# A change to a kernel

A Trainium2 kernel in Tile. Each change is traced through the code before it is run; then its result is given, and at the end why.

## The inputs

From the reference program:

~~~python
D_MODEL = 1024
BATCH = 1
SEQ = 512
DEPTH = 1
HG_HEADS = 8
HG_DK = 128
HG_DV = 128
HG_WIDTH = HG_HEADS * HG_DK
HG_VWIDTH = HG_HEADS * HG_DV
HG_CHUNK = 64
NSA_HEADS = 16
NSA_KV = 4
NSA_GROUP = NSA_HEADS // NSA_KV
NSA_DH = 64
NSA_WIDTH = NSA_HEADS * NSA_DH
NSA_KVW = NSA_KV * NSA_DH
CMP_LEN = 32
CMP_STRIDE = 16
CMP_HIDDEN = 256
SEL_BLOCK = 64
SEL_TOPK = 16
WINDOW = 512
Q_BLOCK = 64
ROPE_THETA = 500000.0
ROPE_DIM = NSA_DH // 4
D_FF = 4 * D_MODEL
PLE_DIM = 256
EPS = 1e-6
NEG = -1e30
IN_SIZES = [HG_WIDTH, HG_WIDTH, HG_VWIDTH, HG_VWIDTH,
            NSA_WIDTH, 6 * NSA_KVW, 3 * NSA_HEADS,
            D_MODEL, D_MODEL]
N_IN = int(sum(IN_SIZES))
SPLIT_POINTS = [int(v) for v in np.cumsum(IN_SIZES)[:-1]]
kernel_name = "hybrid_hgrn2_nsa_sandwich_block"
_drawn_inputs = setup_inputs
def setup_inputs(seed: int = 0) -> dict:
    key = jax.random.key(seed)
    k = jax.random.split(key, 24)
    f32 = jnp.float32
    nrm = lambda kk, shape, sc: jax.random.normal(kk, shape, f32) * sc
    gain = lambda kk, n: 1.0 + 0.05 * jax.random.normal(kk, (DEPTH, n), f32)
    return {
        "x": nrm(k[0], (BATCH, SEQ, D_MODEL), 1.0),
        "p": nrm(k[1], (DEPTH, BATCH, SEQ, PLE_DIM), 1.0),
        "w_in": nrm(k[2], (DEPTH, D_MODEL, N_IN), D_MODEL ** -0.5),
        "w_branch_a": nrm(k[3], (DEPTH, HG_VWIDTH, D_MODEL), HG_VWIDTH ** -0.5),
        "w_branch_b": nrm(k[4], (DEPTH, NSA_WIDTH, D_MODEL), NSA_WIDTH ** -0.5),
        "w_out": nrm(k[5], (DEPTH, D_MODEL, D_MODEL), D_MODEL ** -0.5),
        "norm_pre_mix": gain(k[6], D_MODEL),
        "norm_post_mix": gain(k[7], D_MODEL),
        "norm_pre_mlp": gain(k[8], D_MODEL),
        "norm_post_mlp": gain(k[9], D_MODEL),
        "hg_lb_logits": nrm(k[10], (DEPTH + 1, HG_WIDTH), 0.5),
        "hg_gnorm": gain(k[11], HG_DV),
        "cmp_pe_k": nrm(k[12], (DEPTH, CMP_LEN, NSA_DH), 0.1),
        "cmp_pe_v": nrm(k[13], (DEPTH, CMP_LEN, NSA_DH), 0.1),
        "cmp_wk1": nrm(k[14], (DEPTH, CMP_LEN * NSA_DH, CMP_HIDDEN), (CMP_LEN * NSA_DH) ** -0.5),
        "cmp_wk2": nrm(k[15], (DEPTH, CMP_HIDDEN, NSA_DH), CMP_HIDDEN ** -0.5),
        "cmp_wv1": nrm(k[16], (DEPTH, CMP_LEN * NSA_DH, CMP_HIDDEN), (CMP_LEN * NSA_DH) ** -0.5),
        "cmp_wv2": nrm(k[17], (DEPTH, CMP_HIDDEN, NSA_DH), CMP_HIDDEN ** -0.5),
        "w_up": nrm(k[18], (DEPTH, D_MODEL, D_FF), D_MODEL ** -0.5),
        "w_down": nrm(k[19], (DEPTH, D_FF, D_MODEL), D_FF ** -0.5),
        "w_ple": nrm(k[20], (DEPTH, PLE_DIM, D_MODEL), PLE_DIM ** -0.5),
        "w_ple_gate": nrm(k[21], (DEPTH, D_MODEL, D_MODEL), D_MODEL ** -0.5),
        "norm_ple": gain(k[22], D_MODEL),
    }
def setup_inputs(seed=0):
    import zlib
    import numpy as np
    out = dict(_drawn_inputs(seed))
    spreads = {}
    factors = {'cmp_pe_k': 8.0}
    for name, (base, spread) in spreads.items():
        noise = np.random.default_rng([zlib.crc32(name.encode()), seed]).standard_normal(out[name].shape)
        drawn = base * np.exp(spread * noise) if base else spread * noise
        out[name] = jnp.asarray(drawn.astype(out[name].dtype))
    for name, factor in factors.items():
        out[name] = (out[name] * factor).astype(out[name].dtype)
    return out
~~~

## The kernel

This version passes the check below.

~~~python
from contextlib import ExitStack
import concourse.bass as bass
import concourse.tile as tile
from concourse import mybir
from concourse._compat import with_exitstack
import concourse._compat as _compat
def _warn_once_fixed(msg, *args, **kwargs):
    pass
_compat.warn_once_per_call_stack = _warn_once_fixed
_compat.log.warn_once_per_call_stack = _warn_once_fixed
try:
    import concourse.bass as _b
    _b.log.warn_once_per_call_stack = _warn_once_fixed
except Exception:
    pass
FT = mybir.dt.float32
FR = mybir.dt.float32r
BF = mybir.dt.bfloat16
U8 = mybir.dt.uint8
AF = mybir.ActivationFunctionType
OP = mybir.AluOpType
AX = mybir.AxisListType
PSUM = bass.MemoryType.PSUM
DRAM = bass.MemoryType.DRAM
T = 512
D = 1024
NT = 4
NK = 8
EPS = 1e-6
HG = 8
LEVELS = [1, 2, 4, 8, 16, 32, 64]
C_KC, C_VC, C_KS, C_VS, C_KW, C_VW = (5120 + 256 * i for i in range(6))
C_NQ, C_GATE, C_GA, C_GB = 4096, 6656, 6704, 7728
@with_exitstack
def hybrid_layer(ctx: ExitStack, tc: tile.TileContext, x, p, w_in, w_branch_a, w_branch_b, w_out,
                 norm_pre_mix, norm_post_mix, norm_pre_mlp, norm_post_mlp, hg_lb_logits, hg_gnorm,
                 cmp_pe_k, cmp_pe_v, cmp_wk1, cmp_wk2, cmp_wv1, cmp_wv2, w_up, w_down, w_ple,
                 w_ple_gate, norm_ple, c_ident, c_rope, c_masks, c_causal, c_cmask, out):
    nc = tc.nc
    pe, act, dve, pool, sp = nc.tensor, nc.scalar, nc.vector, nc.gpsimd, nc.sync
    x, p, out = x[0], p[0, 0], out[0]
    w_in, w_branch_a, w_branch_b, w_out = w_in[0], w_branch_a[0], w_branch_b[0], w_out[0]
    w_up, w_down, w_ple, w_ple_gate = w_up[0], w_down[0], w_ple[0], w_ple_gate[0]
    cmp_pe, cmp_w1, cmp_w2 = ((cmp_pe_k[0], cmp_pe_v[0]), (cmp_wk1[0], cmp_wv1[0]),
                              (cmp_wk2[0], cmp_wv2[0]))
    const = ctx.enter_context(tc.tile_pool(name="const", bufs=1))
    wpool = [tc.alloc_tile_pool(name="wts", bufs=3, side="right")]
    scr = ctx.enter_context(tc.tile_pool(name="scr", bufs=1, space=DRAM))
    def row_bcast(ap, n):
        return bass.AP(tensor=ap.tensor, offset=ap.offset, ap=[[0, 128], [1, n]])
    def k_rows(w, r0, nk, c0, n):
        return w[r0:r0 + nk * 128, c0:c0 + n].rearrange("(k p) c -> p k c", p=128)
    ident = const.tile([128, 128], FT, name="ident")
    identr = const.tile([128, 128], FR, name="identr")
    identb = const.tile([128, 128], BF, name="identb")
    half = const.tile([128, 4], FT, name="half")
    dve.memset(half, -0.5)
    def split(hi, lo, src, lo_eng=None):
        act.copy(hi, src)
        (lo_eng or dve).tensor_sub(lo, src, hi)
    rec, marks = [], []
    def mark(m, w=1.0):
        marks.append((m.ins, w + (marks[-1][1] if marks else 0.0)))
    def spread(scale=1.0):
        n = len(rec)
        for i, ins in enumerate(rec):
            pos = i / n * scale * marks[-1][1] if marks else 0
            after = next((a for a, w in marks if w >= pos), None)
            if after is not None and i:
                tc.add_manual_dep(ins, after.name, mybir.DependencyInfo(
                    mybir.DependencyClass.NoSync, mybir.DependencyReason.DATA), reason="spread")
        rec.clear()
        marks.clear()
    def mm3(ps, lh, ll, rh, rl, first, last):
        rec.append(pe.matmul(ps, lh, rh, start=first, stop=False).ins)
        pe.matmul(ps, lh, rl, start=False, stop=False)
        pe.matmul(ps, ll, rh, start=False, stop=last)
    lo_eng = [dve]
    wcount = [0]
    def weights(parts, shape):
        a, b = shape
        wts = wpool[wcount[0] % len(wpool)]
        wcount[0] += 1
        raw = wts.tile([128, 1024], FT, name="raw", tag="raw", bufs=2 if wts is wpool[0] else 1)[:, :a * b].rearrange(
            "p (a b) -> p a b", a=a)
        for src, (p0, p1), (a0, a1), (c0, c1) in parts:
            sp.dma_start(raw[p0:p1, a0:a1, c0:c1], src)
        hi = wts.tile([128, 1024], FR, name="whi", tag="whi")[:, :a * b].rearrange(
            "p (a b) -> p a b", a=a)
        lo = wts.tile([128, 1024], FR, name="wlo", tag="wlo")[:, :a * b].rearrange(
            "p (a b) -> p a b", a=a)
        split(hi, lo, raw, lo_eng[0])
        return hi, lo
    def w_simple(w, r0, nk, c0, n):
        return weights([(k_rows(w, r0, nk, c0, n), (0, 128), (0, nk), (0, n))], (nk, n))
    def job_t(w, c0, mov, psp, m=128):
        hi, lo = w_simple(w, 0, NK, c0, m)
        ps = psp.tile([128, 512], FT, name="ps", tag="main")
        for k in range(NK):
            mm3(ps[:m], hi[:, k], lo[:, k], mov[0][:, k], mov[1][:, k], k == 0, k == NK - 1)
        return ps
    def job_n(chunks, stat, psp, evac):
        for t in range(NT):
            ps = psp.tile([128, 512], FT, name="ps", tag="main")
            for k in range(NK):
                hi, lo = chunks[k // 4]
                s = slice(t * 128, t * 128 + 128)
                pe_first, pe_last = k == 0, k == NK - 1
                o = ps[:, :256]
                rec.append(pe.matmul(o, stat[0][:, k, s], hi[:, k % 4], start=pe_first, stop=False).ins)
                pe.matmul(o, stat[0][:, k, s], lo[:, k % 4], start=False, stop=False)
                pe.matmul(o, stat[1][:, k, s], hi[:, k % 4], start=False, stop=pe_last)
            evac(t, ps[:, :256])
    def n_chunks(w, cols):
        res = []
        for r in range(2):
            parts, c = [], 0
            for c0, n in cols:
                parts.append((k_rows(w, r * 512, 4, c0, n), (0, 128), (0, 4), (c, c + n)))
                c += n
            res.append(weights(parts, (4, c)))
        return res
    def rstd(dst, ss, eps, pool_):
        m = pool_.tile(list(ss.shape), FT, name="ms", tag="ms")
        dve.tensor_scalar(m, ss, 1.0 / D, eps, op0=OP.mult, op1=OP.add)
        pool.tensor_tensor(dst, m, half[:, :ss.shape[1]], op=OP.pow)
    def transpose4(psp, srcs, tag="tr"):
        ps = psp.tile([128, 512], FT, name="tr", tag=tag)
        for i, s in enumerate(srcs):
            pe.transpose(ps[:, i * 128:(i + 1) * 128], s, ident)
        return ps
    ut_pool = tc.alloc_tile_pool(name="ut", reuse_waits="tile", bufs=1)
    uh = ut_pool.tile([128, NK, 512], FR, name="uh")
    ul = ut_pool.tile([128, NK, 512], FR, name="ul")
    mainp = tc.alloc_tile_pool(name="mainp", reuse_waits="tile", bufs=2, space=PSUM)
    with tc.tile_pool(name="pre", reuse_waits="tile", bufs=2) as pre, \
            tc.tile_pool(name="prep", reuse_waits="tile", bufs=2, space=PSUM) as prep:
        xs = [pre.tile([128, D], FT, name="xt", bufs=4) for _ in range(NT)]
        wn = pre.tile([8, 128], FT, name="wn", bufs=1)
        wcol = pre.tile([128, 8], FT, name="wcol", bufs=1)
        sp.dma_start(xs[0], x[0:128])
        sp.dma_start(ident, c_ident)
        sp.dma_start(wn, norm_pre_mix[0].rearrange("(k c) -> k c", c=128))
        first_chunks = n_chunks(w_in, [(C_KS, 128), (C_VS, 128)])
        for t in range(1, NT):
            sp.dma_start(xs[t], x[t * 128:(t + 1) * 128])
        act.copy(identr, ident)
        dve.tensor_copy(identb, ident)
        pw_ = prep.tile([128, 512], FT, name="tr", tag="tr")
        pe.transpose(pw_[:, :8], wn, ident[:8, :8])
        dve.tensor_copy(wcol, pw_[:, :8])
        for t in range(NT):
            sq = pre.tile([128, D], FT, name="sq")
            ss = pre.tile([128, 1], FT, name="ss")
            rs = pre.tile([128, 1], FT, name="rs")
            act.activation(sq, xs[t], AF.Square, accum_out=ss)
            rstd(rs, ss, EPS, pre)
            un = pre.tile([128, D], FT, name="un")
            dve.tensor_scalar(un, xs[t], rs, None, op0=OP.mult)
            for g in range(2):
                ps = transpose4(prep, [un[:, (4 * g + i) * 128:(4 * g + i + 1) * 128] for i in range(4)])
                for i in range(4):
                    k = 4 * g + i
                    src, s = ps[:, i * 128:i * 128 + 128], slice(t * 128, t * 128 + 128)
                    act.activation(uh[:, k, s], src, AF.Copy, scale=wcol[:, k:k + 1])
                    dve.scalar_tensor_tensor(ul[:, k, s], src, wcol[:, k:k + 1], uh[:, k, s].bitcast(FT),
                                             op0=OP.mult, op1=OP.subtract)
    gA_d = scr.tile([8, 128, 512], FT, name="gA_d")
    gB_d = scr.tile([8, 128, 512], FT, name="gB_d")
    yh_d = scr.tile([128, 8, 512], FT, name="yh_d")
    yl_d = scr.tile([128, 8, 512], FT, name="yl_d")
    def gate_tanh(c0, dst, pl, m0, m1):
        for m in range(m0, m1):
            pb = job_t(w_in, c0 + m * 128, (uh, ul), mainp)
            tg = pl.tile([128, 512], FT, name="gt", tag="gt")
            act.activation(tg, pb, AF.Tanh, scale=0.5)
            act.dma_start(dst[m], tg)
    ns_keep = tc.alloc_tile_pool(name="nsk", reuse_waits="tile", bufs=1, side="right")
    bd = ns_keep.tile([128, 4, 64], FT, name="bd")
    pool.memset(bd, 0.0)
    vch = ns_keep.tile([128, 4, 128], FR, name="vch")
    gate = ns_keep.tile([128, NT, 48], FT, name="gate")
    cmask = ns_keep.tile([128, NT, 32], FT, name="cmask")
    sp.dma_start(cmask, c_cmask.rearrange("(t p) n -> p t n", p=128))
    valid = ns_keep.tile([128, NT], FT, name="valid")
    dve.memset(valid, 1.0)
    dve.tensor_scalar(valid[:, 0:1], cmask[:, 0, 0:1], 0.0, None, op0=OP.is_equal)
    rope = ns_keep.tile([128, NT, 32], FT, name="rope")
    sp.dma_start(rope, c_rope.rearrange("(t p) n -> p t n", p=128))
    causal = ns_keep.tile([128, 128], BF, name="causal")
    cf = ns_keep.tile([128, 128], FT, name="cf")
    sp.dma_start(cf, c_causal)
    dve.tensor_copy(causal, cf)
    cp = tc.alloc_tile_pool(name="cp", reuse_waits="tile", bufs=1)
    prp = tc.alloc_tile_pool(name="prp", reuse_waits="tile", bufs=2, space=PSUM)
    def main_ps():
        return mainp.tile([128, 512], FT, name="ps", tag="main")
    def cmp_ps():
        return prp.tile([128, 512], FT, name="cps", tag="cp")
    pets = []
    for b in range(2):
        pet = cp.tile([128, 16], FT, name=f"pet{b}")
        pen = cp.tile([16, 128], FT, name="pen")
        sp.dma_start(pen, cmp_pe[b].rearrange("(j two) d -> j (two d)", two=2))
        pp = cmp_ps()
        pe.transpose(pp[:, :16], pen, ident[:16, :16])
        act.copy(pet, pp[:, :16])
        pets.append(pet)
    def cmp_load(b):
        kcd = [cp.tile([128, 512], FT, name=f"kcd{g}", bufs=2) for g in range(4)]
        for gp in range(2):
            ps = job_t(w_in, (C_KC, C_VC)[b] + gp * 128, (uh, ul), mainp)
            for j in range(2):
                src = ps[j * 64:j * 64 + 64]
                act.copy(kcd[2 * gp + j][0:64], src)
                dve.tensor_copy(kcd[2 * gp + j][64:128, 0:511], src[:, 1:512])
        return kcd
    def cmp_core(b, kcd):
        pet = pets[b]
        ph = cmp_ps()
        for a in range(2):
            xh = cp.tile([128, 8, 4, 32], FR, name="xh", bufs=2)
            xl = cp.tile([128, 8, 4, 32], FR, name="xl", bufs=2)
            for g in range(4):
                xf = cp.tile([128, 8, 32], FT, name="xf", bufs=2)
                pool.memset(xf[:, :, 31:32], 0.0)
                kv = kcd[g].rearrange("p (n j two) -> p j n two", j=8, two=2)
                dve.tensor_add(xf[:, :, 0:31], kv[:, :, a:a + 31, 0],
                               pet[:, 8 * a:8 * a + 8, None].to_broadcast([128, 8, 31]))
                split(xh[:, :, g], xl[:, :, g], xf)
            for c in range(2):
                hi, lo = w_simple(cmp_w1[b], (2 * a + c) * 512, 4, 0, 256)
                for k in range(4):
                    J = 4 * c + k
                    mm3(ph[:, :256], xh[:, J].rearrange("p g n -> p (g n)"),
                        xl[:, J].rearrange("p g n -> p (g n)"), hi[:, k], lo[:, k],
                        a == 0 and J == 0, a == 1 and J == 7)
        return ph
    def cmp_out(b, ph):
        hx = cp.tile([128, 256], FT, name="hx")
        act.copy(hx, ph[:, :256])
        ht = cp.tile([128, 256], FT, name="ht")
        act.activation(ht, hx, AF.Square)
        dve.tensor_scalar(ht, ht, 0.044715, 1.0, op0=OP.mult, op1=OP.add)
        dve.tensor_mul(ht, ht, hx)
        act.activation(ht, ht, AF.Tanh, scale=0.7978845608028654)
        dve.scalar_tensor_tensor(ht, ht, 1.0, hx, op0=OP.add, op1=OP.mult)
        pt = cmp_ps()
        for i in range(2):
            pe.transpose(pt[:, i * 128:i * 128 + 128], ht[:, i * 128:i * 128 + 128], ident)
        hT = cp.tile([128, 2, 128], FT, name="hT")
        act.copy(hT, pt[:, :256].rearrange("p (a b) -> p a b", a=2))
        w2 = cp.tile([128, 2, 128], FT, name="w2")
        for i in range(2):
            sp.dma_start(w2[:, :, i * 64:i * 64 + 64],
                         cmp_w2[b].rearrange("(k p) c -> p k c", p=128))
        po = cmp_ps()
        if b == 0:
            for i in range(2):
                pe.matmul(po[:, :128], w2[:, i], hT[:, i], start=(i == 0), stop=(i == 1))
            pov = po[:, :128].rearrange("p (g n) -> p g n", g=4)
            for j in range(2):
                act.activation(bd[j * 64:j * 64 + 64, :, j * 32:j * 32 + 32],
                               pov[j * 64:j * 64 + 64], AF.Copy, scale=0.5)
        else:
            for g in range(4):
                for i in range(2):
                    pe.matmul(po[:32, g * 64:g * 64 + 64], hT[:, i, g * 32:g * 32 + 32],
                              w2[:, i, 0:64], start=(i == 0), stop=(i == 1))
            vc = cp.tile([32, 4, 64], FT, name="vc")
            act.activation(vc, po[:32, :256].rearrange("p (g d) -> p g d", g=4), AF.Copy, scale=0.5)
            for r in range(0, 128, 32):
                act.copy(vch[r:r + 32, :, 0:64], vc)
                dve.tensor_sub(vch[r:r + 32, :, 64:128], vc, vch[0:32, :, 0:64])
    def gate_job():
        pg = job_t(w_in, C_GATE, (uh, ul), mainp, m=48)
        gt = cp.tile([48, 512], FT, name="gt")
        act.activation(gt, pg[:48], AF.Tanh, scale=0.5)
        pp = cmp_ps()
        for t in range(NT):
            pe.transpose(pp[:, t * 48:t * 48 + 48], gt[:, t * 128:t * 128 + 128], ident[:48, :48])
        dve.tensor_scalar(gate, pp[:, :192].rearrange("p (t n) -> p t n", t=4), 1.0, None, op0=OP.add)
        dve.tensor_mul(gate[:, :, 0:16], gate[:, :, 0:16],
                       valid[:, :, None].to_broadcast([128, 4, 16]))
    ns = tc.alloc_tile_pool(name="ns", reuse_waits="tile", bufs=2, side="right")
    def rope_apply(xn, t, H):
        c = rope[:, t, None, 0:16].to_broadcast([128, H, 16])
        s1 = rope[:, t, None, 16:24].to_broadcast([128, H, 8])
        s2 = rope[:, t, None, 24:32].to_broadcast([128, H, 8])
        a = ns.tile([128, H, 16], FT, name="ra", tag=f"ra{H}")
        b = ns.tile([128, H, 16], FT, name="rb", tag=f"rb{H}")
        pool.tensor_mul(a, xn[:, :, 0:16], c)
        pool.tensor_mul(b[:, :, 0:8], xn[:, :, 8:16], s1)
        pool.tensor_mul(b[:, :, 8:16], xn[:, :, 0:8], s2)
        pool.tensor_add(a, a, b)
        return a
    trp = [prp, "tr"]
    def tr_r(srcs):
        ps = trp[0].tile([128, 512], FR, name="trr", tag=trp[1])
        for i, s in enumerate(srcs):
            pe.transpose(ps[:, i * 128:(i + 1) * 128], s, identr)
        return ps
    def kv_job(pr, ck, cv, kdst, vdst, chunks=None):
        KH, KL, V = [], [], vdst
        st = ns.tile([128, 2, NT, 2, 128], FR, name="stage", bufs=1)
        hn, ln = st[:, 0], st[:, 1]
        def evac(t, ps):
            kn = ns.tile([128, 2, 64], FT, name="knat")
            act.copy(kn, ps[:, 0:128].rearrange("p (g d) -> p g d", g=2))
            ra = rope_apply(kn, t, 2)
            dve.tensor_copy(kn[:, :, 0:16], ra)
            k2 = kn[:, :, None, :].to_broadcast([128, 2, 2, 64])
            h2 = hn[:, t].rearrange("p g (a d) -> p g a d", a=2)
            act.copy(h2, k2)
            dve.tensor_sub(ln[:, t].rearrange("p g (a d) -> p g a d", a=2), k2, h2)
            for j in range(2):
                s = ps[:, 128 + j * 64:192 + j * 64]
                split(V[j][:, t, 0:64], V[j][:, t, 64:128], s)
        job_n(chunks or n_chunks(w_in, [(ck + pr * 128, 128), (cv + pr * 128, 128)]),
              (uh, ul), mainp, evac)
        for j in range(2):
            for src, dst, e in ((hn, KH, 0), (ln, KL, 1)):
                ps = tr_r([src[:, t, j] for t in range(NT)])
                kt = kdst[2 * j + e]
                if e:
                    act.copy(kt, ps.bitcast(FT))
                else:
                    dve.tensor_copy(kt, ps)
                dst.append(kt)
        return KH, KL, V
    def q_job(g):
        return q_rest(*q_main(g))
    def q_main(g):
        qsn = ns.tile([128, NT, 4, 128], FR, name="stage", bufs=1)
        qn = ns.tile([128, NT, 256], FT, name="qn", bufs=1)
        def evac(t, ps):
            act.activation(qn[:, t], ps, AF.Copy, scale=0.125)
            q4 = qn[:, t].rearrange("p (h d) -> p h d", h=4)
            ra = rope_apply(q4, t, 4)
            act.copy(qsn[:, t, :, 0:16], ra)
            act.copy(qsn[:, t, :, 16:64], q4[:, :, 16:64])
            dve.tensor_sub(qsn[:, t, :, 64:80], ra, qsn[:, t, :, 0:16])
            dve.tensor_sub(qsn[:, t, :, 80:128], q4[:, :, 16:64], qsn[:, t, :, 16:64])
        job_n(n_chunks(w_in, [(C_NQ + g * 256, 256)]), (uh, ul), mainp, evac)
        return qsn, qn
    def q_rest(qsn, qn):
        qs = [ns.tile([128, 512], FR, name="qs", tag="qs", bufs=8) for _ in range(4)]
        for h in range(4):
            ps = tr_r([qsn[:, t, h] for t in range(NT)])
            if h % 2:
                act.copy(qs[h], ps.bitcast(FT))
            else:
                dve.tensor_copy(qs[h], ps)
        qt = []
        for i in range(2):
            ps = trp[0].tile([128, 512], FT, name="trq", tag=trp[1])
            for t in range(NT):
                pe.transpose(ps[:, t * 128:t * 128 + 128], qn[:, t, i * 128:i * 128 + 128], ident)
            qq = ns.tile([128, 512], FT, name="qt", bufs=2)
            act.copy(qq, ps)
            qt.append(qq)
        return qs, qt
    def cmp_soft(g, qt):
        pc = trp[0].tile([128, 512], FT, name="pc", tag=trp[1])
        for t in range(NT):
            for i in range(2):
                o = t * 128 + i * 64
                pe.matmul(pc[:, o:o + 64], qt[i][:, t * 128:t * 128 + 128], bd[:, g],
                          start=True, stop=True)
        sc = ns.tile([128, NT, 4, 32], FT, name="sc")
        dve.tensor_add(sc, pc.rearrange("p (t h n) -> p t h n", t=4, h=4),
                       cmask[:, :, None, :].to_broadcast([128, NT, 4, 32]))
        s3 = sc.rearrange("p t h n -> p (t h) n")
        mx = ns.tile([128, 16], FT, name="cmx")
        dve.tensor_reduce(mx, s3, axis=AX.X, op=OP.max)
        dve.tensor_sub(s3, s3, mx[:, :, None].to_broadcast([128, 16, 32]))
        act.activation(s3, s3, AF.Exp)
        sm = ns.tile([128, 16], FT, name="csm")
        dve.tensor_reduce(sm, s3, axis=AX.X, op=OP.add)
        rc = ns.tile([128, 16], FT, name="crc")
        dve.reciprocal(rc, sm)
        dve.tensor_mul(rc.rearrange("p (t h) -> p t h", t=4), rc.rearrange("p (t h) -> p t h", t=4),
                       gate[:, :, 4 * g:4 * g + 4])
        pool.tensor_mul(s3, s3, rc[:, :, None].to_broadcast([128, 16, 32]))
        return sc
    def cmp_probs(sc):
        chl = []
        for t in range(NT):
            pct = trp[0].tile([128, 512], FT, name="pct", tag=trp[1])
            for h in range(4):
                pe.transpose(pct[:32, h * 128:h * 128 + 128], sc[:, t, h], ident)
            if t % 2 == 0:
                chl.append(ns.tile([128, 512], FR, name="chl", bufs=4))
            o, c = t % 2 * 64, chl[-1]
            act.copy(c[o:o + 32], pct[:32])
            dve.tensor_sub(c[o + 32:o + 64], pct[:32], c[o:o + 32])
        return chl
    def attend(g, qs, chl, kvs):
        P2, j = divmod(g, 2)
        def scores(t, br):
            KH, KL, V = kvs[br]
            q, nk = slice(t * 128, t * 128 + 128), (t + 1) * 128
            Ps, sums = [], at.tile([128, 4], FT, name="sums", bufs=4)
            for h in range(4):
                ps = nsp.tile([128, 512], FT, name="ps_s", tag="sc")
                pe.matmul(ps[:, :nk], qs[h][:, q], KH[j][:, :nk], start=True, stop=False)
                pe.matmul(ps[:, :nk], qs[h][:, q], KL[j][:, :nk], start=False, stop=False)
                mark(pe.matmul(ps[:, nk - 128:nk], identb, causal, start=False, stop=True), nk / 512)
                nm = at.tile([128, 1], FT, name="nm", bufs=6)
                dve.tensor_reduce(nm, ps[:, :nk], axis=AX.X, op=OP.max, negate=True)
                pt = at.tile([128, 512], FT, name="P", bufs=8)
                act.activation(pt[:, :nk], ps[:, :nk], AF.Exp, bias=nm, accum_out=sums[:, h:h + 1])
                Ps.append(pt)
            r = at.tile([128, 4], FT, name="r", bufs=4)
            dve.reciprocal(r, sums)
            gi = 16 * (br + 1) + 4 * g
            dve.tensor_mul(r, r, gate[:, t, gi:gi + 4])
            for h in range(4):
                if h < 3:
                    dve.tensor_scalar(Ps[h][:, :nk], Ps[h][:, :nk], r[:, h:h + 1], None, op0=OP.mult)
                else:
                    act.activation(Ps[h][:, :nk], Ps[h][:, :nk], AF.Copy, scale=r[:, h:h + 1])
            return Ps
        def values(t, br, Ps, py):
            V = kvs[br][2]
            for kt in range(t + 1):
                ps = transpose4(nsp, [Ps[h][:, kt * 128:kt * 128 + 128] for h in range(4)])
                hi = at.tile([128, 512], FR, name="pth")
                lo = at.tile([128, 512], FR, name="ptl")
                split(hi, lo, ps)
                pe.matmul(py, V[j][:, kt], hi, start=(br == 0 and kt == 0), stop=False)
                mark(pe.matmul(py, V[j][:, kt], lo, start=False, stop=False), 1.0)
        def store(t, py):
            q = slice(t * 128, t * 128 + 128)
            a, b = slice(j * 64, j * 64 + 64), slice(64 - j * 64, 128 - j * 64)
            tmp = at.tile([128, 512], FT, name="ytmp", bufs=1)
            act.activation(tmp[a], py[b], AF.Copy, scale=0.5)
            dve.scalar_tensor_tensor(tmp[a], py[a], 0.5, tmp[a], op0=OP.mult, op1=OP.add)
            yh = at.tile([128, 512], FR, name="yh", bufs=1)
            yl = at.tile([128, 512], FR, name="yl", bufs=1)
            act.copy(yh[a], tmp[a])
            pool.tensor_sub(yl[a], tmp[a], yh[a])
            for e, d, o in ((act, yh_d, yh), (pool, yl_d, yl)):
                e.dma_start(d[a, 4 * P2:4 * P2 + 4, q],
                            o.bitcast(FT)[a].rearrange("p (h t) -> p h t", h=4))
        steps = [(t, br) for t in range(NT) for br in range(2)]
        pend = scores(*steps[0])
        yield True
        for i, (t, br) in enumerate(steps):
            nxt = scores(*steps[i + 1]) if i + 1 < len(steps) else None
            if br == 0:
                py = nsp.tile([128, 512], FT, name="py", tag="py")
            values(t, br, pend, py)
            pend = nxt
            if br:
                o = t % 2 * 64
                pe.matmul(py, vch[o:o + 64, g], chl[t // 2][o:o + 64], start=False, stop=True)
                store(t, py)
            yield True
    def together(*gens):
        live = list(gens)
        while live:
            live = [g for g in live if next(g, None) is not None]
    def ks_tiles():
        return [[ns.tile([128, 512], FR, name="kt", bufs=8) for _ in range(4)] for _ in range(2)]
    def kv_tiles(pl):
        return ([[pl.tile([128, 512], FR, name="kt", bufs=8) for _ in range(4)] for _ in range(2)],
                [[pl.tile([128, 4, 128], FR, name="V", bufs=4) for _ in range(2)] for _ in range(2)])
    kv_dst = [kv_tiles(ns)]
    def kv(pr, br, chunks=None):
        return kv_job(pr, (C_KS, C_KW)[br], (C_VS, C_VW)[br], kv_dst[pr][0][br], kv_dst[pr][1][br], chunks)
    gp = tc.alloc_tile_pool(name="gp", reuse_waits="tile", bufs=2)
    k0 = kv(0, 0, first_chunks)
    kcd = cmp_load(0)
    vcd = cmp_load(1)
    k1 = kv(0, 1)
    ph = cmp_core(0, kcd)
    gate_job()
    q0, qt0 = q_job(0)
    cmp_out(0, ph)
    ph = cmp_core(1, vcd)
    gate_tanh(C_GB, gB_d, gp, 0, 1)
    sc0 = cmp_soft(0, qt0)
    gate_tanh(C_GB, gB_d, gp, 1, 2)
    cmp_out(1, ph)
    c0 = cmp_probs(sc0)
    gate_tanh(C_GB, gB_d, gp, 2, 3)
    gp.release()
    cp.release()
    prp.release()
    kv2 = tc.alloc_tile_pool(name="kv2", reuse_waits="tile", bufs=1)
    kv_dst.append(kv_tiles(kv2))
    trp[:] = [mainp, "main"]
    nsp = tc.alloc_tile_pool(name="nsp", reuse_waits="tile", bufs=2, space=PSUM)
    at = gp = tc.alloc_tile_pool(name="at", reuse_waits="tile", bufs=2, side="right")
    lo_eng[0] = pool
    rec.clear()
    def advance(a, na, b=None, nb=0):
        for i in range(max(na, nb)):
            if i < na:
                next(a, None)
            if i < nb:
                next(b, None)
    a0 = attend(0, q0, c0, (k0, k1))
    advance(a0, 6)
    q1 = q_main(1)
    gate_tanh(C_GB, gB_d, gp, 3, 4)
    spread(1)
    q1, qt1 = q_rest(*q1)
    c1 = cmp_probs(cmp_soft(1, qt1))
    a1 = attend(1, q1, c1, (k0, k1))
    advance(a0, 4, a1, 6)
    kb = kv(1, 0)
    kb = kb, kv(1, 1)
    gate_tanh(C_GB, gB_d, gp, 4, 5)
    q2 = q_main(2)
    spread(1)
    q2, qt2 = q_rest(*q2)
    c2 = cmp_probs(cmp_soft(2, qt2))
    a2 = attend(2, q2, c2, kb)
    advance(a1, 4, a2, 6)
    gate_tanh(C_GB, gB_d, gp, 5, 6)
    gate_tanh(C_GB, gB_d, gp, 6, 7)
    q3 = q_main(3)
    spread(1)
    q3, qt3 = q_rest(*q3)
    c3 = cmp_probs(cmp_soft(3, qt3))
    a3 = attend(3, q3, c3, kb)
    advance(a2, 4, a3, 6)
    gate_tanh(C_GB, gB_d, gp, 7, 8)
    gate_tanh(C_GA, gA_d, gp, 0, 1)
    spread(1)
    advance(a3, 4)
    gate_tanh(C_GA, gA_d, gp, 1, 2)
    gate_tanh(C_GA, gA_d, gp, 2, 3)
    spread(1)
    lo_eng[0] = dve
    kv2.release()
    at.release()
    nsp.release()
    ns.release()
    ns_keep.release()
    yt_pool = tc.alloc_tile_pool(name="yt", reuse_waits="tile", bufs=1, side="right")
    yah = yt_pool.tile([128, 8, 512], FR, name="yah")
    yal = yt_pool.tile([128, 8, 512], FR, name="yal")
    hg = tc.alloc_tile_pool(name="hg", reuse_waits="tile", bufs=2)
    hgp = tc.alloc_tile_pool(name="hgp", reuse_waits="tile", bufs=3, space=PSUM)
    lbl = hg.tile([16, 128], FT, name="lbl", bufs=1)
    sp.dma_start(lbl, hg_lb_logits.rearrange("l (h c) -> (l h) c", c=128))
    lbp = hgp.tile([128, 512], FT, name="lbp", tag="misc")
    pe.transpose(lbp[:, :16], lbl, ident[:16, :16])
    lbt = hg.tile([128, 16], FT, name="lbt", bufs=1)
    dve.tensor_copy(lbt, lbp[:, :16])
    lbd = hg.tile([128, 8], FT, name="lbd", bufs=1)
    dve.tensor_sub(lbd, lbt[:, 0:8], lbt[:, 8:16])
    act.activation(lbd, lbd, AF.Tanh, scale=0.5)
    lba = hg.tile([128, 8], FT, name="lba", bufs=1)
    lbb = hg.tile([128, 8], FT, name="lbb", bufs=1)
    lbn = hg.tile([128, 8], FT, name="lbn", bufs=1)
    dve.tensor_scalar(lba, lbd, -0.25, 0.25, op0=OP.mult, op1=OP.add)
    dve.tensor_scalar(lbb, lbd, 0.25, 0.75, op0=OP.mult, op1=OP.add)
    dve.tensor_scalar(lbn, lba, -1.0, None, op0=OP.mult)
    masks = hg.tile([128, 448], U8, name="masks", bufs=1)
    maskf = wpool[0].tile([128, 1024], FT, name="raw", tag="raw", bufs=2)[:, :448]
    sp.dma_start(maskf, c_masks)
    dve.tensor_copy(masks, maskf)
    gnr = hg.tile([128, 128], FT, name="gnr", bufs=1)
    sp.dma_start(gnr, row_bcast(hg_gnorm, 128))
    dve.tensor_scalar(gnr, gnr, 0.5, None, op0=OP.mult)
    ATs = []
    for i in range(2):
        at = hg.tile([128, 4, 128], FT, name=f"at{i}", bufs=1)
        pool.memset(at, 0.0)
        ATs.append(at)
    def hgrn_main(pr):
        v = hg.tile([128, NT, 256], FT, name="v")
        job_n(n_chunks(w_in, [(2048 + pr * 256, 256)]), (uh, ul), mainp,
              lambda t, ps: act.copy(v[:, t], ps))
        g2 = hg.tile([128, NT, 256], FT, name="g2")
        def evac_g(t, ps):
            tg = hg.tile([128, 256], FT, name="tg")
            act.activation(tg, ps, AF.Tanh, scale=0.5)
            dve.scalar_tensor_tensor(tg, tg, 1.0, ps, op0=OP.add, op1=OP.mult)
            pool.tensor_mul(g2[:, t].rearrange("p (j c) -> p j c", j=2),
                            tg.rearrange("p (j c) -> p j c", j=2),
                            gnr[:, None, :].to_broadcast([128, 2, 128]))
        job_n(n_chunks(w_in, [(3072 + pr * 256, 256)]), (uh, ul), mainp, evac_g)
        heads = []
        for j in range(2):
            h = 2 * pr + j
            pf = job_t(w_in, 1024 + h * 128, (uh, ul), mainp)
            th = hg.tile([128, 512], FT, name="th")
            act.activation(th, pf, AF.Tanh, scale=0.5)
            f = hg.tile([128, 512], FT, name="f", bufs=4)
            dve.tensor_scalar(f, th, lba[:, h:h + 1], lbb[:, h:h + 1], op0=OP.mult, op1=OP.add)
            ks = hg.tile([128, 512], FT, name="ks", bufs=4)
            dve.tensor_scalar(ks, th, lbn[:, h:h + 1], lba[:, h:h + 1], op0=OP.mult, op1=OP.add)
            pq = job_t(w_in, h * 128, (uh, ul), mainp)
            tq = hg.tile([128, 512], FT, name="tq")
            act.activation(tq, pq, AF.Tanh, scale=0.5)
            q0 = hg.tile([128, 512], FT, name="q0", bufs=4)
            dve.scalar_tensor_tensor(q0, tq, 1.0, pq, op0=OP.add, op1=OP.mult)
            qp = hg.tile([128, 512], FT, name="qp", bufs=4)
            pool.tensor_mul(qp, q0, f)
            heads.append((f, ks, q0, qp))
        return heads, v, g2
    def hgrn_head(h, f, ks, q0, qp, v, g2):
        j = h % 2
        at = ATs[j]
        def second(ap, b):
            return ap.rearrange("p (n two b) -> p n two b", two=2, b=b)[:, :, 1, :]
        def level(l):
            b = LEVELS[l]
            ps = hgp.tile([128, 4, 64], FT, name="lev", tag="lev", bufs=3)
            for c in range(4):
                s = slice(c * 128, c * 128 + 128)
                pe.matmul(ps[:, c].rearrange("p (n b) -> p n b", b=b), ks[:, s], second(qp[:, s], b),
                          start=True, stop=True)
            return ps
        def place(l, ps):
            b = LEVELS[l]
            if b >= 32:
                for s0 in range(0, 128, 2 * b):
                    act.copy(at[s0:s0 + b, :, s0 + b:s0 + 2 * b],
                             ps[s0:s0 + b, :, s0 // 2:s0 // 2 + b])
                return
            dst = at.rearrange("p c (n two b) -> p c n two b", two=2, b=b)[:, :, :, 1, :]
            m = masks[:, 128 + 64 * l:192 + 64 * l].rearrange("p (n b) -> p n b", b=b)
            dve.copy_predicated(dst, m[:, None].to_broadcast([128, 4, 64 // b, b]),
                                ps.rearrange("p c (n b) -> p c n b", b=b))
        pd = hgp.tile([128, 4, 128], FT, name="lev0", tag="lev", bufs=3)
        for c in range(4):
            pe.matmul(pd[:, c], ks[:, c * 128:c * 128 + 128], q0[:, c * 128:c * 128 + 128],
                      start=True, stop=True)
        dve.copy_predicated(at, masks[:, None, 0:128].to_broadcast([128, 4, 128]), pd)
        p0 = None
        tot = f
        for l, b in enumerate(LEVELS):
            p1 = level(l)
            nb = 512 // (2 * b)
            tv = tot.rearrange("p (n two) -> p n two", two=2)
            qv = qp.rearrange("p (n two b) -> p n two b", two=2, b=b)[:, :, 1, :]
            kv = ks.rearrange("p (n two b) -> p n two b", two=2, b=b)[:, :, 0, :]
            dve.tensor_mul(qv, qv, tv[:, :, 0:1].to_broadcast([128, nb, b]))
            pool.tensor_mul(kv, kv, tv[:, :, 1:2].to_broadcast([128, nb, b]))
            nt_ = hg.tile([128, nb], FT, name=f"tot{b}")
            dve.tensor_mul(nt_, tv[:, :, 0], tv[:, :, 1])
            tot = nt_
            if l:
                place(l - 1, p0)
            p0 = p1
            yield True
        place(len(LEVELS) - 1, p0)
        pk = hgp.tile([128, 512], FT, name="pk", tag="misc")
        for c in range(3):
            pe.transpose(pk[:, c * 128:c * 128 + 128], ks[:, c * 128:c * 128 + 128], ident)
        yield True
        kn = hg.tile([128, 384], FT, name="kn")
        act.copy(kn, pk[:, :384])
        vj = v[:, :, j * 128:(j + 1) * 128]
        pu = hgp.tile([128, 512], FT, name="pu", tag="misc")
        for c in range(3):
            pe.matmul(pu[:, c * 128:c * 128 + 128], kn[:, c * 128:c * 128 + 128], vj[:, c],
                      start=True, stop=True)
        yield True
        S = hg.tile([128, 3, 128], FT, name="S")
        act.copy(S[:, 0], pu[:, 0:128])
        for c in range(1, 3):
            dve.scalar_tensor_tensor(S[:, c], S[:, c - 1], tot[:, c:c + 1],
                                     pu[:, c * 128:c * 128 + 128], op0=OP.mult, op1=OP.add)
        po = hgp.tile([128, 512], FT, name="po", tag="misc")
        for c in range(4):
            s = slice(c * 128, c * 128 + 128)
            pe.matmul(po[:, s], at[:, c], vj[:, c], start=True, stop=(c == 0))
            if c:
                pe.matmul(po[:, s], qp[:, s], S[:, c - 1], start=False, stop=True)
        yield True
        sq = hg.tile([128, 512], FT, name="hsq")
        act.activation(sq, po, AF.Square)
        ss = hg.tile([128, 4], FT, name="ss")
        dve.tensor_reduce(ss, sq.rearrange("p (c d) -> p c d", c=4), axis=AX.X, op=OP.add)
        ms = hg.tile([128, 4], FT, name="hms")
        dve.tensor_scalar(ms, ss, 1.0 / 128, EPS * 512.0, op0=OP.mult, op1=OP.add)
        rs = hg.tile([128, 4], FT, name="hrs")
        pool.tensor_tensor(rs, ms, half, op=OP.pow)
        yield True
        gr = hg.tile([128, 4, 128], FT, name="gr")
        pool.tensor_mul(gr, g2[:, :, j * 128:(j + 1) * 128],
                        rs[:, :, None].to_broadcast([128, 4, 128]))
        y = hg.tile([128, 4, 128], FT, name="y")
        dve.tensor_mul(y, po.rearrange("p (c d) -> p c d", c=4), gr)
        yield True
        py = transpose4(hgp, [y[:, c] for c in range(4)], tag="misc")
        split(yah[:, h], yal[:, h], py)
    for pr in range(4):
        heads, v, g2 = hgrn_main(pr)
        live = [hgrn_head(2 * pr + j, *heads[j], v, g2) for j in range(2)]
        while live:
            live = [g for g in live if next(g, None) is not None]
    gate_tanh(C_GA, gA_d, hg, 3, 8)
    hgp.release()
    hg.release()
    ut_pool.release()
    yb_pool = ctx.enter_context(tc.tile_pool(name="yb", reuse_waits="tile", bufs=1))
    hpool = ctx.enter_context(tc.tile_pool(name="hp", reuse_waits="tile", bufs=1))
    h1 = hpool.tile([128, NT, D], FT, name="h1")
    facc = hpool.tile([128, NT, D], FT, name="facc")
    wpool.append(tc.alloc_tile_pool(name="wtx", reuse_waits="tile", bufs=3))
    mg = tc.alloc_tile_pool(name="mg", reuse_waits="tile", bufs=1)
    mgh = mg.tile([128, 8, 512], FR, name="mgh")
    mgl = mg.tile([128, 8, 512], FR, name="mgl")
    ybh = yb_pool.tile([128, 8, 512], FR, name="ybh", tag="yh")
    ybl = yb_pool.tile([128, 8, 512], FR, name="ybl", tag="yl")
    for k in range(8):
        sp.dma_start(ybh[:, k].bitcast(FT), yh_d[:, k])
        sp.dma_start(ybl[:, k].bitcast(FT), yl_d[:, k])
    wb = w_branch_b.rearrange("(a j k p) c -> j p a k c", a=2, j=2, p=64)
    with tc.tile_pool(name="mm", reuse_waits="tile", bufs=2, side="right") as mm:
        for m in range(8):
            ta = mm.tile([128, 512], FT, name="ta")
            pool.dma_start(ta, gA_d[m])
            tb = mm.tile([128, 512], FT, name="tb")
            pool.dma_start(tb, gB_d[m])
            hi, lo = weights([(wb[j, :, a, :, m * 128:(m + 1) * 128], (j * 64, j * 64 + 64),
                               (4 * a, 4 * a + 4), (0, 128)) for j in range(2) for a in range(2)],
                             (8, 128))
            pb = mainp.tile([128, 512], FT, name="ps", tag="main")
            for k in range(NK):
                mm3(pb, hi[:, k], lo[:, k], ybh[:, k], ybl[:, k], k == 0, k == NK - 1)
            dve.scalar_tensor_tensor(tb, tb, 1.0, pb, op0=OP.add, op1=OP.mult)
            pa = job_t(w_branch_a, m * 128, (yah, yal), mainp)
            dve.scalar_tensor_tensor(ta, ta, 1.0, pa, op0=OP.add, op1=OP.mult)
            dve.tensor_add(tb, tb, ta)
            split(mgh[:, m], mgl[:, m], tb)
    mainp.release()
    yt_pool.release()
    tp = ctx.enter_context(tc.tile_pool(name="tp", reuse_waits="tile", bufs=2, space=PSUM))
    vh = yb_pool.tile([128, NK, 512], FR, name="vh", tag="yh")
    vl = yb_pool.tile([128, NK, 512], FR, name="vl", tag="yl")
    def row(pool_, w, name):
        r = pool_.tile([128, D], FT, name=name, bufs=1)
        pool.dma_start(r, row_bcast(w, D))
        return r
    def to_t(src, t, hi, lo):
        for g in range(2):
            ps = transpose4(tp, [src[:, (4 * g + i) * 128:(4 * g + i + 1) * 128] for i in range(4)])
            s = (slice(None), slice(4 * g, 4 * g + 4), slice(t * 128, t * 128 + 128))
            split(hi[s], lo[s], ps.rearrange("p (k t) -> p k t", k=4))
    def proj_n(w, stat, nk, evac):
        for c in range(2):
            ch = [w_simple(w, kk * 128, 2, c * 512, 512) for kk in range(0, nk, 2)]
            for t in range(NT):
                ps = tp.tile([128, 512], FT, name="acc", tag="acc", bufs=3)
                s = slice(t * 128, t * 128 + 128)
                for k in range(nk):
                    hi, lo = ch[k // 2]
                    pe.matmul(ps, stat[0][:, k, s], hi[:, k % 2], start=(k == 0), stop=False)
                    pe.matmul(ps, stat[0][:, k, s], lo[:, k % 2], start=False, stop=False)
                    pe.matmul(ps, stat[1][:, k, s], hi[:, k % 2], start=False, stop=(k == nk - 1))
                evac(c, t, ps)
    def halves(ap):
        return [ap[:, 0:512], ap[:, 512:1024]]
    def sumsq(pl, src, dst):
        sq = pl.tile([128, 512], FT, name="sqs", bufs=1)
        act.activation(sq, src, AF.Square, accum_out=dst)
    def rms(pl, ss, eps):
        a = pl.tile([128, 1], FT, name="rsa")
        b = pl.tile([128, 1], FT, name="rsb")
        r = pl.tile([128, 1], FT, name="rsr")
        dve.tensor_scalar(a, ss[:, 0:1], 1.0 / D, eps, op0=OP.mult, op1=OP.add)
        dve.scalar_tensor_tensor(b, ss[:, 1:2], 1.0 / D, a, op0=OP.mult, op1=OP.add)
        pool.tensor_tensor(r, b, half[:, 0:1], op=OP.pow)
        return r
    def residual(pl, zws, ss, eps, base, dst):
        r = rms(pl, ss, eps)
        for z, b, d in zip(zws, halves(base), halves(dst)):
            dve.scalar_tensor_tensor(d, z, r, b, op0=OP.mult, op1=OP.add)
    with tc.tile_pool(name="wo", reuse_waits="tile", bufs=2, side="right") as wo:
        w_post = row(wo, norm_post_mix, "w_post")
        w_pre = row(wo, norm_pre_mlp, "w_pre")
        sss = [wo.tile([128, 2], FT, name="ssz", bufs=4) for _ in range(NT)]
        def evac_o(c, t, ps):
            sumsq(wo, ps, sss[t][:, c:c + 1])
            zw = halves(facc[:, t])[c]
            dve.tensor_mul(zw, ps, halves(w_post)[c])
            if c == 0:
                return
            xt = wo.tile([128, D], FT, name="xt")
            pool.dma_start(xt, x[t * 128:(t + 1) * 128])
            residual(wo, halves(facc[:, t]), sss[t], 4 * EPS, xt, h1[:, t])
            s2 = wo.tile([128, 2], FT, name="ssh")
            for i, hh in enumerate(halves(h1[:, t])):
                sumsq(wo, hh, s2[:, i:i + 1])
            r = rms(wo, s2, EPS)
            vn = wo.tile([128, D], FT, name="vn")
            for hh, w, d in zip(halves(h1[:, t]), halves(w_pre), halves(vn)):
                dve.scalar_tensor_tensor(d, hh, r, w, op0=OP.mult, op1=OP.mult)
            to_t(vn, t, vh, vl)
        proj_n(w_out, (mgh, mgl), NK, evac_o)
    mg.release()
    pn = wpool[0].tile([128, 1024], FT, name="raw", tag="raw", bufs=2).rearrange(
        "p (t c) -> p t c", t=NT)
    sp.dma_start(pn, p.rearrange("(t q) c -> q t c", q=128))
    pq = tc.alloc_tile_pool(name="pq", reuse_waits="tile", bufs=1)
    pth = pq.tile([128, 2, 512], FR, name="pth")
    ptl = pq.tile([128, 2, 512], FR, name="ptl")
    for i in range(2):
        ps = transpose4(tp, [pn[:, t, i * 128:(i + 1) * 128] for t in range(NT)])
        split(pth[:, i], ptl[:, i], ps)
    with tc.tile_pool(name="ff", reuse_waits="tile", bufs=2, side="right") as ff:
        fhl = [[ff.tile([128, NK, 512], FR, name=f"f{e}{i}", bufs=1) for e in "hl"] for i in range(2)]
        ssf = [pq.tile([128, 2], FT, name=f"ssf{t}") for t in range(NT)]
        def up_mm(ps, wt, n0, n1):
            for k in range(NK):
                mm3(ps[:, n0:n1], wt[0][:, k], wt[1][:, k], vh[:, k, n0:n1], vl[:, k, n0:n1],
                    k == 0, k == NK - 1)
        for qd in range(4):
            fh, fl = fhl[qd % 2]
            def up_evac(m, ps):
                r = ff.tile([128, 512], FT, name="r")
                act.activation(r, ps, AF.Relu)
                act.activation(r, r, AF.Square)
                split(fh[:, m], fl[:, m], r)
            early = 4 if qd == 0 else 0
            held = []
            for m in range(early):
                wt = w_simple(w_up, 0, NK, (qd * 8 + m) * 128, 128)
                ps = tp.tile([128, 512], FT, name="up", tag="up", bufs=3)
                up_mm(ps, wt, 0, 256)
                held.append((wt, ps))
                if len(held) == 3:
                    w_, p_ = held.pop(0)
                    up_mm(p_, w_, 256, 512)
                    up_evac(m - 2, p_)
            for i, (wt, ps) in enumerate(held):
                up_mm(ps, wt, 256, 512)
                up_evac(early - len(held) + i, ps)
            for m in range(early, 8):
                wt = w_simple(w_up, 0, NK, (qd * 8 + m) * 128, 128)
                ps = tp.tile([128, 512], FT, name="up", tag="up", bufs=3)
                up_mm(ps, wt, 0, 512)
                up_evac(m, ps)
            def evac_d(c, t, ps, qd=qd):
                d = facc[:, t, c * 512:c * 512 + 512]
                if qd == 0:
                    act.copy(d, ps)
                else:
                    dve.tensor_add(d, ps, d)
                if qd == 3:
                    sumsq(ff, d, ssf[t][:, c:c + 1])
                    dve.tensor_mul(d, d, halves(w_post2)[c])
            if qd < 3:
                proj_n(w_down[qd * 1024:(qd + 1) * 1024], (fh, fl), NK, evac_d)
        w_post2 = row(pq, norm_post_mlp, "w_post2")
        def evac_d3(c, t, ps):
            evac_d(c, t, ps)
            if c == 1:
                residual(ff, halves(facc[:, t]), ssf[t], EPS, h1[:, t], h1[:, t])
                to_t(h1[:, t], t, vh2, vl2)
        vh2 = yb_pool.tile([128, NK, 512], FR, name="vh2", tag="yh")
        vl2 = yb_pool.tile([128, NK, 512], FR, name="vl2", tag="yl")
        proj_n(w_down[3072:4096], (fh, fl), NK, evac_d3)
    with tc.tile_pool(name="pl", reuse_waits="tile", bufs=2, side="right") as pl:
        pw = pl.tile([128, NT, D], FT, name="pw", bufs=1)
        w_pl = row(pl, norm_ple, "w_pl")
        proj_n(w_ple, (pth, ptl), 2,
               lambda c, t, ps: act.copy(pw[:, t, c * 512:c * 512 + 512], ps))
        sse = [pl.tile([128, 2], FT, name="sse", bufs=4) for _ in range(NT)]
        def evac_e(c, t, ps):
            tg = pl.tile([128, 512], FT, name="tg")
            act.activation(tg, ps, AF.Tanh, scale=0.5)
            d = pw[:, t, c * 512:c * 512 + 512]
            dve.scalar_tensor_tensor(d, tg, 1.0, d, op0=OP.add, op1=OP.mult)
            sumsq(pl, d, sse[t][:, c:c + 1])
            dve.tensor_mul(d, d, halves(w_pl)[c])
            if c == 1:
                o = pl.tile([128, D], FT, name="o")
                residual(pl, halves(pw[:, t]), sse[t], 4 * EPS, h1[:, t], o)
                for i in range(2):
                    sp.dma_start(out[t * 128:(t + 1) * 128, i * 512:i * 512 + 512],
                                 o[:, i * 512:i * 512 + 512])
        proj_n(w_ple_gate, (vh2, vl2), NK, evac_e)
    pq.release()
    wpool[1].release()
    wpool[0].release()
_INS = ['x', 'p', 'w_in', 'w_branch_a', 'w_branch_b', 'w_out', 'norm_pre_mix', 'norm_post_mix',
        'norm_pre_mlp', 'norm_post_mlp', 'hg_lb_logits', 'hg_gnorm', 'cmp_pe_k', 'cmp_pe_v',
        'cmp_wk1', 'cmp_wk2', 'cmp_wv1', 'cmp_wv2', 'w_up', 'w_down', 'w_ple', 'w_ple_gate',
        'norm_ple']
def _constants():
    import numpy as np
    ident = np.eye(128, dtype=np.float32)
    inv = np.asarray(500000.0 ** (-np.arange(8) * 2.0 / 16), np.float32)
    ang = np.arange(T, dtype=np.float32)[:, None] * inv[None, :]
    c, s = np.cos(ang), np.sin(ang)
    rope = np.concatenate([c, c, -s, s], axis=1).astype(np.float32)
    i = np.arange(128)
    masks = [i[:, None] == i[None, :]]
    for b in LEVELS[:5]:
        t = i[i // b % 2 == 1]
        masks.append((i[:, None] // (2 * b) == t[None, :] // (2 * b)) & (i[:, None] // b % 2 == 0))
    masks = np.concatenate(masks, axis=1).astype(np.float32)
    causal = np.where(i[None, :] <= i[:, None], 0.0, -1e30).astype(np.float32)
    n = np.arange(32)
    cmask = np.where((n[None, :] * 16 + 31 <= np.arange(T)[:, None]) & (n[None, :] < 31),
                     0.0, -1e30).astype(np.float32)
    cmask[:, 31] = -2e30
    return {'c_ident': ident, 'c_rope': rope, 'c_masks': masks, 'c_causal': causal, 'c_cmask': cmask}
def kernel(**inputs):
    import numpy as _np
    import concourse.bacc as _bacc
    import concourse.tile as _tile
    from concourse import mybir as _mybir
    from concourse.bass_utils import run_bass_kernel_spmd as _run
    nc = _bacc.Bacc("TRN2", target_bir_lowering=False, num_devices=1)
    arrays, args = {}, []
    for name, a in [(n, inputs[n]) for n in _INS] + list(_constants().items()):
        a = _np.ascontiguousarray(a)
        arrays[f"in_{name}_dram"] = a
        args.append(nc.dram_tensor(f"in_{name}_dram", a.shape, _mybir.dt.from_np(a.dtype), kind="ExternalInput").ap())
    args.append(nc.dram_tensor("out_0_dram", (1, T, D), _mybir.dt.float32, kind="ExternalOutput").ap())
    with _tile.TileContext(nc, schedule_with_timeline_sim=True) as tc:
        hybrid_layer(tc, *args)
    r = _run(nc, [arrays], core_ids=[0])
    return r.results[0]["out_0_dram"]
~~~

## The check

Each version is built for the chip and then run in the instruction-level simulator with its race detector on. The run must end, and the outputs must be finite and agree with the reference within bounds. A version can fail by a data race, a semaphore race, a deadlock, NaN or inf, wrong values, a read of memory that it has not written, or a refusal by the build. The simulator fills memory that was never written with NaN and refuses most reads of bytes that still belong to an earlier tile. Tile gives a tile its slot at its first write; tiles of one tag take their slots in the order in which the code first writes them, while other ready work may be reordered; a deadlock over slots is found when the kernel is built.

## Change 1, to the kernel above

~~~diff
--- before.py
+++ after.py
@@ -504,13 +504,13 @@
     a0 = attend(0, q0, c0, (k0, k1))
     advance(a0, 6)
     q1 = q_main(1)
+    kb = kv(1, 0)
     gate_tanh(C_GB, gB_d, gp, 3, 4)
     spread(1)
     q1, qt1 = q_rest(*q1)
     c1 = cmp_probs(cmp_soft(1, qt1))
     a1 = attend(1, q1, c1, (k0, k1))
-    advance(a0, 4, a1, 6)
-    kb = kv(1, 0)
+    advance(a0, 4, a1, 5)
     kb = kb, kv(1, 1)
     gate_tanh(C_GB, gB_d, gp, 4, 5)
     q2 = q_main(2)
@@ -518,7 +518,7 @@
     q2, qt2 = q_rest(*q2)
     c2 = cmp_probs(cmp_soft(2, qt2))
     a2 = attend(2, q2, c2, kb)
-    advance(a1, 4, a2, 6)
+    advance(a1, 5, a2, 5)
     gate_tanh(C_GB, gB_d, gp, 5, 6)
     gate_tanh(C_GB, gB_d, gp, 6, 7)
     q3 = q_main(3)
@@ -526,11 +526,11 @@
     q3, qt3 = q_rest(*q3)
     c3 = cmp_probs(cmp_soft(3, qt3))
     a3 = attend(3, q3, c3, kb)
-    advance(a2, 4, a3, 6)
+    advance(a2, 5, a3, 5)
     gate_tanh(C_GB, gB_d, gp, 7, 8)
     gate_tanh(C_GA, gA_d, gp, 0, 1)
     spread(1)
-    advance(a3, 4)
+    advance(a3, 5)
     gate_tanh(C_GA, gA_d, gp, 1, 2)
     gate_tanh(C_GA, gA_d, gp, 2, 3)
     spread(1)
~~~

### Trace

1. Hunks in order.
 - Hunk 1: `kb = kv(1, 0)` moves from after `advance(a0, 4, a1, 6)` to directly after `q1 = q_main(1)`. It touches pool `ns` (tags `stage`, `knat`), `mainp` tag `main`, weight tiles, and `kv2` tiles. `a1` takes 5 steps instead of 6.
 - Hunk 2: `advance(a1, 5, a2, 5)` replaces 4 and 6.
 - Hunk 3: `advance(a2, 5, a3, 5)`, and the last `advance(a3, 5)`.

2. Generator counts. `attend` yields once after `scores(*steps[0])` and once for each of 8 steps, so 9 in total. a0 gets 6+4, and a1, a2 and a3 get 5+5 each. All reach 9, and the extra `next(a, None)` is harmless. Every `store` is still issued.

3. Tiles shared by the generators. `qs` has 8 slots, four per group. `q_rest` for group 2 reuses group 0's slots after a0 is finished, and group 3 reuses group 1's after a1's tenth step. `chl` has 4 slots, two per group, with the same order. `py` has 2 slots, and at most two generators are open. These hold.

4. `P` has 8 slots; two pending groups fill them. Can the next `scores` block the `values` that frees them? `values` transposes through `transpose4(nsp, ...)`, whose default tag is `tr`, separate from `sc`. The freeing transposes therefore need no `sc` slot, so the new counts bring no stall here.

5. Destination tiles of the moved call. `kv_dst[1]` comes from `kv2`, allocated before a0 starts, with 8 `kt` and 4 `V` slots. `kv(1, 0)` fills `kv_dst[1][0][0]` and `kv_dst[1][1][0]`, and nothing earlier occupies them. `kb` is bound before `kb = kb, kv(1, 1)`. Names are sound.

6. The `stage` tag. `q_main` makes `qsn = ns.tile([128, NT, 4, 128], FR, name="stage", bufs=1)`, and `kv_job` makes `st = ns.tile([128, 2, NT, 2, 128], FR, name="stage", bufs=1)`. Both share one slot. `q_main(1)` writes `qsn` first. Its last readers are `tr_r([qsn[:, t, h] for t in range(NT)])` in `q_rest`, which now comes after `kv(1, 0)`. So `st` cannot get the slot until those transposes have run. Can they be moved ahead of the `st` writes?

7. The transposes write tiles of `trp[0].tile(..., tag=trp[1])`, and by then `trp[:] = [mainp, "main"]` with 2 slots. First writes within `main` keep code order: four `job_n` tiles of `kv(1, 0)`, four `tr_r` tiles of `kv(1, 0)`, one `gate_tanh` tile, then the `tr_r` tiles of `q_rest`. The `tr_r` tiles of `kv(1, 0)` read `hn` and `ln`, which are `st`. They cannot be written before `st` is, yet they precede the ones that free `qsn`.

8. By hand, through `evac`:
 - t=0: `act.copy(kn, ps...)` takes a `knat` slot, and the V splits read `ps`, so that bank is freed. `act.copy(h2, k2)` must write `st`, so it waits, and `kn` stays held.
 - t=1: the second `knat` slot goes the same way.
 - t=2: `kn` needs a slot held by t=0, whose reader is the waiting write to `st`. This `ps` keeps its bank.
 - t=3: the other `main` bank is kept likewise.

 Both `main` slots are now stuck, and no `q_rest` transpose can take one.

9. Is there another way out? `rec` and `spread` only add ordering edges, which remove none of these waits. The a0 steps and the `sc`, `tr` and `py` tags lie outside the cycle. In the version before the change, `q_rest(*q1)` came before `kv(1, 0)`, so `qsn` was released in time.

10. The later `q_main(2)` and `q_main(3)` are each followed by `q_rest` with only `gate_tanh` between, which uses no `stage`. The one cycle is the moved call: `st` waits for `qsn`'s release, that release waits for the `q_rest` transposes, those wait for a `main` slot, and the `main` slots wait for `st`. It does not depend on timing, since slot order within the tag is fixed. The forecast is a deadlock over slots, found when the kernel is built, before any value is computed.

Verdict before the run: it deadlocks (chance of passing: 3 in 100).

### Result

The version deadlocked.

~~~text
DeadlockException: Deadlock detected!
Tile stage_2072 (needed by I-2121, InstTensorCopy from kernel.py::314) is waiting for a slot of tag 'stage' (without tag= or offset=, a tile's tag is its name) of pool 'ns' (bufs=1); all of that tag's slots are held by stage_1914.
Tile knat_2192 (needed by I-2193, InstTensorCopy from kernel.py::309) is waiting for a slot of tag 'knat' (without tag= or offset=, a tile's tag is its name) of pool 'ns' (bufs=2); all of that tag's slots are held by knat_2112, knat_2152.
Tile raw_3149 (needed by I-3150, InstDMACopy from kernel.py::87) is waiting for a slot of tag 'raw' (without tag= or offset=, a tile's tag is its name) of pool 'wts' (bufs=2); all of that tag's slots are held by raw_3107, raw_3143.
Tile whi_3109 (needed by I-3111, InstTensorCopy from kernel.py::59) is waiting for a slot of tag 'whi' (without tag= or offset=, a tile's tag is its name) of pool 'wts' (bufs=3); all of that tag's slots are held by whi_2273, whi_2912, whi_2919.
If the tiles on a line above must be live at the same time, raise bufs= for their tag or give some of them another tag.
  line 922, in kernel: with _tile.TileContext(nc, schedule_with_timeline_sim=True) as tc:
~~~

## Trying a fix

Steps 6 to 8 found it: `stage_2072` is `st`, blocked by `stage_1914`, `qsn`; `knat_2112` and `knat_2152` are t=0 and t=1, `knat_2192` t=2. `kv(1, 0)` must not separate `q_main(1)` from `q_rest`; placing it first keeps it early, before `spread(1)`.

~~~diff
--- before.py
+++ after.py
@@ -504,6 +504,6 @@
     a0 = attend(0, q0, c0, (k0, k1))
     advance(a0, 6)
+    kb = kv(1, 0)
     q1 = q_main(1)
-    kb = kv(1, 0)
     gate_tanh(C_GB, gB_d, gp, 3, 4)
     spread(1)
~~~

`kv(1, 0)` now writes and transposes `st` before `qsn` asks for the `stage` slot, and only `gate_tanh` stands between `q_main(1)` and `q_rest`. No pool grows. The 5 and 5 counts give one more overlapped pair of steps, with eight `P` slots full, but `values` frees them through tag `tr` and two `py` slots suffice. The added `spread` edges point back to a0 matmuls, which need nothing from the job. A hidden slot stall remains a small risk. Chance of passing: 90 in 100.

The patched version passed the check.

The run confirms that `stage` no longer stalls. The patch cures the fault, adds no edge or slot and gives up only the tried order of `kv(1, 0)` and `q_main(1)`. "must not separate" is too strong: a second `stage` slot might do. "only `gate_tanh`" omits `spread(1)`. The counts passed together, not alone; the patched version was not run on a chip.

## Why change 1 failed

The rule that decides it, from the stated slot order: a single slot shared under one tag is freed by the last reader of its tile, and that reader cannot run while its own output tile waits, in another tag's first-write order, behind tiles whose inputs need that slot. Before the change `q_rest(*q1)` came ahead of `kv(1, 0)`, so the reader stood first in both orders.

On a chip. The build stops while the instructions are being ordered, so no program exists and nothing reaches a chip.

The trace in hindsight. Steps 6 and 7 decide it and hold: one `stage` slot, and a `main` order that places the readers of `st` before the transposes that free `qsn`. Step 8's stall of `knat` at t=2 appears in the message; its claim that both `main` banks end up stuck is not named there, and the order in step 7 closes the cycle without it.

Step 10 is false in one detail: only `spread(1)` stands between `q_main(2)` or `q_main(3)` and its `q_rest`, and the `gate_tanh` calls stand before `q_main`. Neither uses `stage`, so its conclusion holds.

The failing build says nothing on steps 2 to 4. The patched version keeps every changed `advance` count and passed, which supports those steps for its own order.

To carry over. When a call is moved between a tile's producer and its last reader, list the tags both use: where the moved call needs a slot of a shared tag and the waiting tiles hold them all, check whether the reader that frees one also waits, in another tag's write order, behind the moved call. A tag with one slot is the plainest case.
